# A change to a kernel

A Trainium2 kernel in Tile. Each change is traced through the code before it is run; then its result is given, and at the end why.

## The inputs

From the reference program:

~~~python
D_MODEL = 1024
BATCH = 1
SEQ = 256
DEPTH = 1
MEM_LEN = 256
D_CONV = D_MODEL
CONV_KERNEL = 31
D_SHORT = D_MODEL
SHORT_KERNEL = 3
D_POOL = D_MODEL
POOL_WINDOWS = (2, 4, 8, 16)
N_POOL_GROUPS = 4
POOL_GROUP = D_POOL // N_POOL_GROUPS
N_BRANCHES = 3
D_IN_PROJ = 2 * D_CONV + 3 * D_SHORT + D_POOL + N_BRANCHES * D_MODEL
N_XHEADS = 4
XHEAD_DIM = D_MODEL // N_XHEADS
N_EXPERTS = 32
TOP_K = 4
D_EXPERT = D_MODEL
SWIGLU_LIMIT = 7.0
SWIGLU_ALPHA = 1.702
EXPERT_BLOCK = 128
DEEPNORM_ALPHA = float((2 * DEPTH) ** 0.25)
DEEPNORM_BETA = float((8 * DEPTH) ** -0.25)
LN_EPS = 1e-5
kernel_name = "hybrid_conv_pool_xattn_moe_deepnorm"
~~~

The reference program's inputs, by name, type and shape:

~~~text
x: float32 [1, 256, 1024]
mem: float32 [1, 256, 1024]
mem_ln_g: float32 [1024]
mem_ln_b: float32 [1024]
w_in: float32 [1, 1024, 9216]
b_in: float32 [1, 9216]
conv_a_w: float32 [1, 31, 1024]
conv_a_b: float32 [1, 1024]
ln_a_g: float32 [1, 1024]
ln_a_b: float32 [1, 1024]
w_a_out: float32 [1, 1024, 1024]
b_a_out: float32 [1, 1024]
conv_b_w: float32 [1, 3, 1024]
w_b_out: float32 [1, 1024, 1024]
pool_w: float32 [1, 4, 256, 256]
pool_scale: float32 [1, 1024]
w_mix_out: float32 [1, 1024, 1024]
ln1_g: float32 [1, 1024]
ln1_b: float32 [1, 1024]
w_xq: float32 [1, 1024, 1024]
w_xk: float32 [1, 1024, 1024]
w_xv: float32 [1, 1024, 1024]
w_xo: float32 [1, 1024, 1024]
ln2_g: float32 [1, 1024]
ln2_b: float32 [1, 1024]
router_w: float32 [1, 1024, 32]
router_b: float32 [1, 32]
w_gu: float32 [1, 32, 1024, 2048]
b_gu: float32 [1, 32, 2048]
w_down: float32 [1, 32, 1024, 1024]
b_down: float32 [1, 32, 1024]
ln3_g: float32 [1, 1024]
ln3_b: float32 [1, 1024]
~~~

## The kernel

This version passes the check below. Parts that the changes do not touch are left out, as marked.

~~~python
from contextlib import ExitStack
from collections import deque
import numpy as np
import concourse.bass as bass
import concourse.tile as tile
from concourse import mybir
from concourse.bass import ds
from concourse._compat import with_exitstack
FP = mybir.dt.float32
FR = mybir.dt.float32r
BF = mybir.dt.bfloat16
I32 = mybir.dt.int32
AF = mybir.ActivationFunctionType
OP = mybir.AluOpType
AX = mybir.AxisListType.X
PSUM = bass.MemoryType.PSUM
D = 1024
T = 256
NE = 32
TAPS = 31
CAP = 64
# ... lines 22 to 26 left out
PC = {}
_n = 0
for _name, _w in (("b_in", 72), ("conv_a", 8 * TAPS), ("conv_a_b", 8), ("ln_a_g", 8), ("ln_a_b", 8),
                  ("b_a_out", 8), ("conv_b", 24), ("pool_scale", 8), ("inv", 64), ("mem_g", 8), ("mem_b", 8),
                  ("ln2_g", 8), ("ln2_b", 8), ("router", 256), ("router_b", 32), ("b_gu", 512), ("ln3", 16), ("ln1", 16)):
    PC[_name] = _n
    _n += _w
NPAR = _n
NPAR1 = PC["router"]
# ... lines 36 to 66 left out
UW = 2048
# ... lines 68 to 70 left out
R3, R2, R1 = (f"raw{u % 3}" for u in range(NU - 3, NU))
YS, YN = R1, f"whl{S1}"
NW = NE * 12
FIRST = (("ra0", (0, 1)), ("ra1", (2, 3)), ("rab", (4, 9)), ("re0", (5, 6)), ("re1", (7, 8)), ("C", (10, 11)), ("P", (12, 13)),
         ("raw", (14,)), (f"whl{S3}", (15,)), (f"whl{S2}", (16,)), ("rb", (17,)), ("A", (18, 19)), ("Q", (20, 21)))
WRAP = ("ra0", "ra1", "re0", "re1", "rab", "C", "P", "raw", f"whl{S3}", f"whl{S2}", "rb", "A", "Q")
ONES = ("raw", f"whl{S3}", f"whl{S2}", "rb")
# ... lines 78 to 87 left out
                out.append((h, tuple(range(n, n + w))))
                n += w
    return out
CHUNKS = later_chunks()
assert all(len(c) == 1 or c[0] % 2 == 0 for _, c in CHUNKS)
RE_AT = 106
RE_STEP = 2
EARLY = {u: i for i, u in enumerate(tuple(range(28, 28 + 4 * 10, 4)) + tuple(range(RE_AT, RE_AT + RE_STEP * 8, RE_STEP)))}
RAB_AT = (NU - 11, NU - 10)
C_AT = tuple(range(NU - 8, NU - 4))
P_AT = tuple(range(NU - 4, NU))
SLACK = 4
# ... lines 100 to 106 stand in the diff
HEAD = ((3, 4), (3, 4), (3, 4), (2, 3))
class Paced:
    def __init__(self, engine, clock, key):
        self._e, self._c, self._k = engine, clock, key
    def __getattr__(self, name):
        f = getattr(self._e, name)
        def call(*args, **kw):
            o = kw.get("out", args[0] if args else None)
            n = 1
            for x in o.shape[1:]:
                n *= x
            if self._k == "pe":
# ... lines 119 to 123 left out
            elif self._k == "act":
# ... lines 125 to 137 left out
def trunk(ctx, tc, xT, xn, mem, wd, wm, bdn, par, rows, out, upto=None):
    nc = tc.nc
    clock = {"pe": 6.0, "dve": 4.0, "act": 4.0, "step": 0, "hold": 0}
    POOL, SP = nc.gpsimd, nc.sync
    PE, DVE, ACT = (Paced(e, clock, k) for e, k in ((nc.tensor, "pe"), (nc.vector, "dve"), (nc.scalar, "act")))
    ctx.enter_context(tc.manual_schedule())
    perm = ctx.enter_context(tc.tile_pool(name="perm", bufs=1))
    ringA = ctx.enter_context(tc.tile_pool(name="ringA", bufs=1))
# ... lines 146 to 150 left out
    wp = ctx.enter_context(tc.tile_pool(name="weights", bufs=1))
# ... lines 152 to 158 left out
    raw, whl, whi, wlo = {}, {}, {}, {}
    LOOK = 2
    def load(u):
        raw[u] = wp.tile([128, D], FP, name="raw", tag=f"raw{u % 3}")
        SP.dma_start(out=raw[u], in_=wd[u])
    wpair = wm.rearrange("(n j) p c -> n (j p c)", j=2).rearrange("n (p x) -> n p x", p=128)
    rab = ringA.tile([128, 2, UW], FP, name="rab", tag="rab")
# ... lines 166 to 170 left out
    qt = home("Q", [128, 2, UW], FP, "q_t")
# ... lines 172 to 174 left out
    pieces = (slice(0, 2), slice(2, 5), slice(5, 8))
    SP.dma_start(out=x_raw[:, pieces[0]], in_=xT[:, pieces[0]])
    load(0)
    SP.dma_start(out=x_raw[:, pieces[1]], in_=xT[:, pieces[1]])
    SP.dma_start(out=x_raw[:, pieces[2]], in_=xT[:, pieces[2]])
    load(1)
    pt = perm.tile([128, NPAR], FP, name="par")
    SP.dma_start(out=pt[:, :NPAR1], in_=par[:, :NPAR1])
    load(2)
    memn = ep.tile([128, 2, D], FP, name="memn", tag="e1")
    def mem_load():
        SP.dma_start(out=memn, in_=mem.rearrange("(c p) d -> p c d", p=128))
# ... lines 187 to 206 stand in the diff
    POOL.iota(jp, pattern=[[1, 128]], base=0, channel_multiplier=-1)
    ident = perm.tile([128, 128], FP, name="ident")
    DVE.tensor_scalar(ident, jp, 0.0, None, op0=OP.is_equal)
    ones = perm.tile([128, 128], FP, name="ones")
    DVE.memset(ones, 1.0 / D)
    dummy = perm.tile([128, 1], FP, name="dummy")
    eps = perm.tile([128, 1], FP, name="eps")
    DVE.memset(eps, EPS)
    onesb = perm.tile([128, 128], BF, name="onesb")
    DVE.memset(onesb, 1.0)
    below = perm.tile([128, 128], BF, name="below")
    DVE.tensor_scalar(below, jp, 0.0, None, op0=OP.is_gt)
    slots = perm.tile([128, CAP], FP, name="slots")
    POOL.iota(slots, pattern=[[1, CAP]], base=1, channel_multiplier=0, allow_small_or_imprecise_dtypes=True)
    def split(hi, lo, src):
        ACT.activation(hi, src, AF.Copy)
        DVE.tensor_tensor(lo, src, hi, op=OP.subtract)
# ... lines 224 to 229 left out
    def split_raw(u):
        if u in NATIVE:
            return
        whl[u] = wp.tile([128, 2, D], FR, name="whl", tag=f"whl{SLOT[u]}")
        whi[u], wlo[u] = whl[u][:, 0], whl[u][:, 1]
        split(whi[u], wlo[u], raw[u])
# ... lines 236 to 239 left out
    def ptile(name="pt"):
        return pp.tile([128, 512], FP, name=name, tag="pt", bufs=3)
    def mm_ch(u, hi, lo, rw):
        p = pd()[:, :T]
        if u in NATIVE:
            w = raw[u].rearrange("p (k c) -> p k c", k=8)
# ... lines 246 to 256 left out
    def mm_tok(u, acc, hi, lo, rw, kp, first, last):
        for c in range(2):
            for k in range(2):
                kk = 2 * kp + k
                s, e = first and k == 0, last and k == 1
                ts = slice(c * 128, c * 128 + 128)
                ws = slice(k * 512, k * 512 + 512)
                if u in NATIVE:
                    PE.matmul(acc[c], rw[:, kk, ts], raw[u][:, ws], start=s, stop=e)
                else:
                    PE.matmul(acc[c], hi[:, kk, ts], whi[u][:, ws], start=s, stop=False)
                    PE.matmul(acc[c], lo[:, kk, ts], whi[u][:, ws], start=False, stop=False)
                    PE.matmul(acc[c], hi[:, kk, ts], wlo[u][:, ws], start=False, stop=e)
    def mm_quarter(u, acc, hi, lo, half):
        h = whi[u].rearrange("p (k n) -> p k n", k=4)
        l = wlo[u].rearrange("p (k n) -> p k n", k=4)
        for c in range(2):
            ts = slice(c * 128, c * 128 + 128)
            for k in range(4):
                kk = 4 * half + k
                PE.matmul(acc[c], hi[:, kk, ts], h[:, k, :], start=(kk == 0), stop=False)
                PE.matmul(acc[c], hi[:, kk, ts], l[:, k, :], start=False, stop=False)
                PE.matmul(acc[c], lo[:, kk, ts], h[:, k, :], start=False, stop=(kk == 7))
# ... lines 280 to 285 stand in the diff
        while urgent and clock["dve"] < limit:
            urgent.popleft()()
        while clock["dve"] < limit and conv_step():
            pass
        while bg and clock["dve"] < limit and clock["step"] >= clock["hold"]:
            fn, hold = bg.popleft()
            fn()
            if hold:
                clock["hold"] = clock["step"] + hold
    def flush_bg():
        while conv_step():
            pass
# ... lines 298 to 301 left out
    def at(key, fn):
        later.setdefault(key, []).append(fn)
    def ln_rows(at_, j):
        r = at_.rearrange("p (a d) -> p a d", a=2)
        for a in range(2):
            POOL.dma_start(out=r[:, a, :], in_=rows[2 * j + a:2 * j + a + 1, :].to_broadcast([128, D]))
        return r
    def ln_tiles(n):
        st = perm.tile([128, 2, 2, 6], FP, name=f"st{n}", tag="ln_st")
        mv = perm.tile([128, 2, 2], FP, name=f"mv{n}", tag="ln_mv")
        rs = perm.tile([128, 3, 2], FP, name=f"rs{n}", tag="ln_rs")
        return st, mv, rs
    def ln_part(t, c, h, st):
        DVE.bn_stats(out=st[:, c, h, :], in_=t[:, c, h * 512:(h + 1) * 512])
    def ln_scale(c, st, mv, rs, shift):
        c0, c1 = (c, c + 1) if c is not None else (0, 2)
        for k in range(c0, c1):
            DVE.bn_aggr(out=mv[:, k, :], in_=st[:, k])
        ACT.activation(rs[:, 0, c0:c1], mv[:, c0:c1, 1], AF.Sqrt, bias=eps)
        DVE.reciprocal(rs[:, 1, c0:c1], rs[:, 0, c0:c1])
        if shift:
            DVE.scalar_tensor_tensor(rs[:, 2, c0:c1], mv[:, c0:c1, 0], -1.0, rs[:, 1, c0:c1],
                                     op0=OP.mult, op1=OP.mult)
    def ln_apply(o, t, c, mv, rs, g, b):
        DVE.scalar_tensor_tensor(t[:, c, :], t[:, c, :], mv[:, c, 0:1], g, op0=OP.subtract, op1=OP.mult)
        DVE.scalar_tensor_tensor(o[:, c, :], t[:, c, :], rs[:, 1, c:c + 1], b, op0=OP.mult, op1=OP.add)
    def ln_unit(o, t, c, mv, rs, act):
        if act:
            ACT.activation(o[:, c, :], t[:, c, :], AF.Identity, scale=rs[:, 1, c:c + 1], bias=rs[:, 2, c:c + 1])
        else:
            DVE.tensor_scalar(o[:, c, :], t[:, c, :], mv[:, c, 0:1], rs[:, 1, c:c + 1],
                              op0=OP.subtract, op1=OP.mult)
    def mem_norm(u):
        st, mv, rs = mem_ln = [perm.tile([128] + list(x.shape[1:]), FP, name=f"mem{i}")
                               for i, x in enumerate(ln_tiles(0))]
        def stats(c):
            for h in range(2):
                ln_part(memn, c, h, st)
            DVE.bn_aggr(out=mv[:, c, :], in_=st[:, c])
        def root():
            ACT.activation(rs[:, 0, :], mv[:, :, 1], AF.Sqrt, bias=eps)
        def scale():
            DVE.reciprocal(rs[:, 1, :], rs[:, 0, :])
            DVE.scalar_tensor_tensor(rs[:, 2, :], mv[:, :, 0], -1.0, rs[:, 1, :], op0=OP.mult, op1=OP.mult)
        def turn(j):
            p = ptile("tr").rearrange("p (d t) -> p d t", d=2)
            for c in range(2):
                for d in range(2):
                    k = 2 * j + d
                    PE.transpose(p[:, d, c * 128:(c + 1) * 128], memn[:, c, k * 128:(k + 1) * 128], ident)
# ... lines 352 to 355 left out
            at(("post", u + 12 + j), ev)
        at(("post", u), mem_load)
        at(("post", u + 4), lambda: stats(0))
        at(("post", u + 5), lambda: stats(1))
        at(("post", u + 7), root)
        at(("post", u + 8), scale)
        for c in range(2):
            at(("post", u + 9 + c), lambda c=c: ln_unit(memn, memn, c, mv, rs, True))
        for j in range(4):
            at(("post", u + 11 + j), lambda j=j: turn(j))
    upad = [ep.tile([128, TAPS - 1 + T], FP, name=f"u{i}") for i in range(8)]
    for i in range(8):
        POOL.memset(upad[i][:, :TAPS - 1], 0.0)
# ... lines 369 to 383 left out
    def conv_tap(i, k):
        if (i, k) in prods:
            a = aconv[:, i:i + 2, :]
            DVE.tensor_tensor(a, a, prods.pop((i, k)), op=OP.add)
            return
        for j in (i, i + 1):
            a = aconv[:, j, :]
            DVE.scalar_tensor_tensor(a, upad[j][:, k:k + T], pc("conv_a", j * TAPS + k), a, op0=OP.mult, op1=OP.add)
# ... lines 392 to 394 left out
    def conv_plan():
        while len(active) < 2 and ready:
            active.append(ready.popleft())
        if active:
# ... lines 399 to 402 left out
            elif clock["act"] < clock["pe"] + ASLACK:
# ... lines 404 to 420 left out
    def conv_sum(i):
        if i == 0:
            csum["s"] = upad[0][:, :T]
            DVE.tensor_tensor(csum["s"], aconv[:, 0], aconv[:, 1], op=OP.add)
        else:
            for j in range(2):
                DVE.tensor_tensor(csum["s"], csum["s"], aconv[:, i + j], op=OP.add)
    def ln_a():
# ... lines 429 to 435 left out
        def center():
            for h in range(2):
                s = slice(4 * h, 4 * h + 4)
                DVE.tensor_tensor(aconv[:, s], aconv[:, s], box["p"][:, None, :].to_broadcast([128, 4, T]),
                                  op=OP.subtract)
                ACT.activation(sq[:, s], aconv[:, s], AF.Square)
        def tree():
            DVE.tensor_tensor(sq[:, 0:2], sq[:, 0:2], sq[:, 2:4], op=OP.add)
            DVE.tensor_tensor(sq[:, 4:6], sq[:, 4:6], sq[:, 6:8], op=OP.add)
            DVE.tensor_tensor(sq[:, 0:2], sq[:, 0:2], sq[:, 4:6], op=OP.add)
            DVE.tensor_tensor(sq[:, 0], sq[:, 0], sq[:, 1], op=OP.add)
# ... lines 447 to 453 left out
        def quarter(h):
            s = slice(2 * h, 2 * h + 2)
            DVE.tensor_tensor(aconv[:, s], aconv[:, s], box["r"][:, None, :].to_broadcast([128, 2, T]), op=OP.mult)
            for i in range(2 * h, 2 * h + 2):
                ACT.activation(sq[:, i, :], aconv[:, i, :], AF.Sigmoid, bias=pc("ln_a_b", i), scale=pc("ln_a_g", i))
                DVE.tensor_scalar(box["y"][:, i, :], aconv[:, i, :], pc("ln_a_g", i), pc("ln_a_b", i),
                                  op0=OP.mult, op1=OP.add)
        def finish(h):
            s = slice(2 * h, 2 * h + 2)
            y = box["y"][:, s]
            DVE.tensor_tensor(y, y, sq[:, s], op=OP.mult)
            ACT.activation(an_hi[:, s], y, AF.Copy)
        def rest(h):
            s = slice(2 * h, 2 * h + 2)
            DVE.tensor_tensor(an_lo[:, s], box["y"][:, s], an_hi[:, s], op=OP.subtract)
# ... lines 469 to 483 left out
    wpad = [dp.tile([128, 2, PADW + T], FP, name=f"wp{i}", tag=f"z{i}") for i in (0, 1, 2, 5)]
    for t in wpad:
        POOL.memset(t[:, :, :PADW], 0.0)
# ... lines 487 to 491 left out
    def pool_in(c, p):
        g, j = divmod(c, 2)
# ... lines 494 to 500 left out
        def grow(k, n):
            src, dst = box["src"], wpad[1 + n % 2]
            DVE.tensor_tensor(dst[:, :, PADW:], src[:, :, PADW:], src[:, :, PADW - k:PADW - k + T], op=OP.add)
            box["src"] = dst
        def fin():
            src = box["src"]
            pf = box["pf"] = dp.tile([128, 2, T], FP, name="pf", tag="z4")
            DVE.scalar_tensor_tensor(pf, src[:, :, PADW:], 1.0 / win, cur[:, :, PADW:], op0=OP.mult, op1=OP.subtract)
# ... lines 509 to 511 left out
            DVE.tensor_tensor(pf[:, :, :win], pf[:, :, :win], cur[:, :, PADW:PADW + win], op=OP.subtract)
# ... lines 513 to 536 left out
    POOL.memset(cpt[:, :, :2], 0.0)
# ... lines 538 to 542 left out
    def ev_v(i, p):
        cv = cpt[:, i % 2, :]
        DVE.scalar_tensor_tensor(cv[:, 2:], p, pc("b_in", 32 + i), hold["gc"], op0=OP.add, op1=OP.mult)
        t = hold["c3"] = tmp("c3")
        def taps():
            w = lambda k: pc("conv_b", i * 3 + k)
            ACT.activation(t, cv[:, 0:T], AF.Identity, scale=w(0))
            DVE.scalar_tensor_tensor(t, cv[:, 1:1 + T], w(1), t, op0=OP.mult, op1=OP.add)
            DVE.scalar_tensor_tensor(t, cv[:, 2:2 + T], w(2), t, op0=OP.mult, op1=OP.add)
        pend.append(taps)
    def ev_gate_b(i, p):
        t = tmp("bu")
        DVE.scalar_tensor_tensor(t, p, pc("b_in", 16 + i), hold["c3"], op0=OP.add, op1=OP.mult)
        split_late(bu_hi[:, i, :], bu_lo[:, i, :], t)
    state = {}
    def ev_q(i, p):
        h, j = divmod(i, 2)
        if j == 0:
            state["q", h] = dp.tile([128, 2, T], FP, name="q", tag=f"z{h % 2}")
        ACT.activation(state["q", h][:, j, :], p, AF.Copy, scale=1.0 / 16.0)
# ... lines 563 to 570 left out
        DVE.tensor_reduce(out=mx[:, 0:2], in_=sp, axis=AX, op=OP.max, negate=True)
# ... lines 572 to 578 left out
    def prob_t(h):
        p = ptile("prT").rearrange("p (m t) -> p m t", m=2)
        for mc in range(2):
            for c in range(2):
                PE.transpose(p[:, mc, c * 128:(c + 1) * 128], state["pr", h][:, c, mc * 128:(mc + 1) * 128], ident)
        t = dp.tile([128, 2, T], FP, name="prTs", tag=f"z{4 + h % 2}")
        ACT.activation(t, p, AF.Copy)
# ... lines 586 to 594 left out
    rw = pt[:, PC["router"]:PC["router"] + 256].rearrange("p (k e) -> p k e", k=8)
    spare = pt[:, PC["conv_a"]:PC["conv_a"] + 4 * NE].rearrange("p (b a e) -> p b a e", b=2, a=2)
    swg = spare[:, 0]
    def router_fold():
# ... lines 599 to 602 left out
        DVE.tensor_tensor(rw, rw, pc("ln2_g", 0, 8)[:, :, None].to_broadcast(sh3), op=OP.mult)
        for a, src in enumerate((rw, wb)):
            DVE.tensor_reduce(out=sw[:, a, :], in_=src.rearrange("p k e -> p e k"), axis=AX, op=OP.add)
        state["sw"] = sw
    def router_sums():
        p = ptile("sw")[:, :2 * NE].rearrange("p (a e) -> p a e", a=2)
        PE.matmul(p, ones, state["sw"], start=True, stop=True)
        DVE.tensor_scalar(swg[:, 0, :], p[:, 0, :], float(D), None, op0=OP.mult)
        DVE.scalar_tensor_tensor(swg[:, 1, :], p[:, 1, :], float(D), pc("router_b", 0, NE), op0=OP.mult, op1=OP.add)
    def ln2_stats(c, q):
        DVE.bn_stats(out=state["st2"][:, c, q, :], in_=state["x1"][:, c, q * T:(q + 1) * T])
    def router_turn(j):
        x1 = state["x1"]
        p = pd("tr").rearrange("p (d t) -> p d t", d=2)
        for c in range(2):
            for d in range(2):
                k = 2 * j + d
                PE.transpose(p[:, d, c * 128:(c + 1) * 128], x1[:, c, k * 128:(k + 1) * 128], ident)
        rT = state["rT", j] = dp.tile([128, 2, T], FP, name="rT", tag=f"z{j}")
        ACT.activation(rT[:, 0], p[:, 0], AF.Copy)
        DVE.tensor_copy(out=rT[:, 1], in_=p[:, 1])
# ... lines 624 to 629 left out
    def residual(base, acc, s, c):
        DVE.scalar_tensor_tensor(base[:, c, s], base[:, c, s], ALPHA, acc, op0=OP.mult, op1=OP.add)
    ring = {}
    pools = {}
    waiting = deque()
    def by_partition(to, of):
        to = to.rearrange("p (j f u r) -> p j u f r", j=2, f=2, u=2)
        of = of.rearrange("p (u f r j) -> p j u f r", u=2, f=2, j=2)
        return [(to[:, j], of[:, j]) for j in range(2)]
    def src(n, a, b):
        o = (n % 2) * UW
        return wpair[n // 2, :, o + a:o + b]
    def new_home(h):
        if h == "raw":
            return [wp.tile([128, D], FP, name="ring", tag=t) for t in (R3, R2)]
        pool = ringA if h.startswith("ra") else pools["re"] if h.startswith("re") else pools["rb"] if h == "rb" \
            else wp if h.startswith("whl") else bp
        return pool.tile([128, UW] if h in ONES else [128, 2, UW], FP, name="ring", tag=h)
    homes = {"rab": rab}
    def place(h, n, i):
# ... lines 650 to 652 left out
        if h == "raw":
            ring[n] = t
        else:
            v = t if h in ONES else t[:, i]
            ring[n] = [v[:, k * D:(k + 1) * D] for k in range(2)]
    def half_load(n, k):
        SP.dma_start(out=ring[n][k], in_=src(n, k * D, (k + 1) * D))
    def chunk_load(h, units, fresh=True):
        if fresh:
            homes.pop(h, None)
        for i, n in enumerate(units):
            place(h, n, i)
        if h == "raw" or units[-1] >= NW - 4:
            for n in units:
                for k in range(2):
                    half_load(n, k)
        elif len(units) == 1:
            SP.dma_start(out=homes[h], in_=src(units[0], 0, UW))
        else:
            SP.dma_start(out=homes[h].rearrange("p j c -> p (j c)"), in_=wpair[units[0] // 2])
# ... lines 673 to 675 left out
    def evac(u, kind, arg, p):
        if kind == "in":
            if arg < 8:
                state["pa"] = p
            elif arg < 16:
                i = arg - 8
                sg = sigm(p, arg, tmp("sg"))
                DVE.scalar_tensor_tensor(upad[i][:, TAPS - 1:], state["pa"], pc("b_in", i), sg,
                                         op0=OP.add, op1=OP.mult)
# ... lines 685 to 688 left out
            elif arg < 24:
                ev_gate_b(arg - 16, p)
            elif arg < 32:
                ev_gate_c(arg - 24, p)
            elif arg < 40:
                ev_v(arg - 32, p)
            elif arg < 48:
                pool_in(arg - 40, p)
            elif arg < 56:
                sigm(p, arg, state["sa"][:, arg - 48, :])
            elif arg < 64:
# ... lines 700 to 702 left out
            else:
# ... lines 704 to 706 left out
                DVE.tensor_tensor(m[:, i, :], m[:, i, :], state["t"], op=OP.add)
        elif kind == "xk":
            ACT.activation(state["K"][:, arg, :], p, AF.Copy)
        elif kind == "b_out":
            state["yb"] = p
        elif kind == "a_out":
            t = tmp("ya")
            DVE.scalar_tensor_tensor(t, p, pc("b_a_out", arg), state["sa"][:, arg, :], op0=OP.add, op1=OP.mult)
            DVE.tensor_tensor(m[:, arg, :], m[:, arg, :], t, op=OP.add)
            split_late(state["m_hi"][:, arg, :], state["m_lo"][:, arg, :], m[:, arg, :])
        elif kind == "xq":
# ... lines 718 to 721 left out
    def step(u):
# ... lines 723 to 736 left out
        elif kind == "pool":
            mm_pool(u, arg)
        elif kind == "xr":
            q, half = arg
            if half == 0:
                state["acc", q] = [pd("acc")[:, :T] for _ in range(2)]
            mm_quarter(u, state["acc", q], state["o_hi"], state["o_lo"], half)
            if half:
                for c in range(2):
                    residual(state["x1"], state["acc", q][c], slice(q * T, (q + 1) * T), c)
                    if q == 2 or c == 0:
                        ln2_stats(c, q)
        else:
            kp, h = arg
            if kp == 0:
                state["acc", h] = [pd("acc") for _ in range(2)]
            acc = state["acc", h]
            if kind == "xv":
                if arg == (0, 0):
                    kv = home("P", [128, 2, UW], FP, "kv")
                    state["K"] = kv[:, 0].rearrange("p (k t) -> p k t", k=8)
                    state["V"] = kv[:, 1].rearrange("p (c d) -> p c d", c=2)
                mm_tok(u, acc, state.get("mem_hi"), state.get("mem_lo"), memT, kp, kp == 0, kp == 3)
                if kp == 3:
                    for c in range(2):
                        ACT.activation(state["V"][:, c, h * 512:(h + 1) * 512], acc[c], AF.Copy)
            else:
                hi, lo = (state["m_hi"], state["m_lo"]) if kind == "mix" else (state["o_hi"], state["o_lo"])
                mm_tok(u, acc, hi, lo, None, kp, kp == 0, kp == 3)
                if kp == 3:
                    if h == 0:
                        state["ln"] = ln_tiles(1 if kind == "mix" else 2)
                    for c in range(2):
                        residual(state["x1"], acc[c], slice(h * 512, (h + 1) * 512), c)
                    for c in range(2):
                        if kind == "mix":
                            ln_part(state["x1"], c, h, state["ln"][0])
# ... lines 774 to 778 left out
        for f in later.pop(("post", u), []):
# ... lines 780 to 783 left out
    for h in range(4):
        u = first["xq", 2 * h + 1]
        at(("post", u + 1), lambda h=h: scores(h))
        at(("post", u + HEAD[h][0]), lambda h=h: prob_t(h))
        at(("post", u + HEAD[h][1]), lambda h=h: pv(h))
    def ln1_tail():
        x1, (st, mv, rs) = state["x1"], state["ln"]
        ln_scale(None, st, mv, rs, False)
        for c in range(2):
            DVE.tensor_scalar(x1[:, c, :], x1[:, c, :], mv[:, c, 0:1], rs[:, 1, c:c + 1],
                              op0=OP.subtract, op1=OP.mult)
    def ln1_affine(c):
        x, r = state["x1"][:, c, :], state["rows1"]
        DVE.tensor_tensor(x, x, r[:, 0, :], op=OP.mult)
        DVE.tensor_tensor(x, x, r[:, 1, :], op=OP.add)
    def ln1_transpose(js):
        if 0 in js:
            _, state["x1_hi"], state["x1_lo"] = hi_lo("C", "x1_hl")
        for j in js:
            p = ptile("tr").rearrange("p (d t) -> p d t", d=2)
            for c in range(2):
                for d in range(2):
                    k = 2 * j + d
                    PE.transpose(p[:, d, c * 128:(c + 1) * 128], state["x1"][:, c, k * 128:(k + 1) * 128], ident)
            s = slice(2 * j, 2 * j + 2)
# ... lines 809 to 813 left out
            DVE.tensor_tensor(state["x1_lo"][:, s, :], t, state["x1_hi"][:, s, :], op=OP.subtract)
    at(("post", first["mix", (3, 1)]), ln1_tail)
    for c in range(2):
        at(("post", first["xq", 0] + AFFINE + c), lambda c=c: ln1_affine(c))
    at(("post", first["mix", (1, 0)]), router_fold)
    at(("post", first["mix", (3, 0)]), router_sums)
# ... lines 820 to 824 left out
    at(("post", first["xr", (2, 1)]), lambda: router_early((0, 1), ()))
    at(("post", first["xr", (3, 0)]), lambda: router_early((2,), (0, 1)))
    def mem_split(j):
        if j == 0:
            _, state["mem_hi"], state["mem_lo"] = hi_lo("A", "mem_hl")
        s = slice(2 * j, 2 * j + 2)
        split(state["mem_hi"][:, s], state["mem_lo"][:, s], memT[:, s])
    for j in range(4):
        at(("post", first["mix", (0, 0)] + MEM_H[j]), lambda j=j: mem_split(j))
    def rows2_scale():
        ACT.activation(state["rows2"], state["rows2"], AF.Copy, scale=ALPHA)
    at(("post", first["xq", 6]), rows2_scale)
    def preload(func):
        ACT.activation(dummy, eps, func)
    at(("post", first["xo", (3, 0)]), lambda: preload(AF.Sqrt))
    for back, js in TURNS:
        at(("post", first["xq", 0] - back), lambda js=js: ln1_transpose(js))
    keep_warm(pd("warm"), WARM[0])
# ... lines 843 to 847 left out
    for u in range(NU):
        kind, arg = ORDER[u]
        if u in EARLY:
            n, k = divmod(EARLY[u], 2)
            if k == 0:
                h, us = next((h, us) for h, us in FIRST if n in us)
                place(h, n, us.index(n))
            half_load(n, k)
        for at_, n0, h in ((RAB_AT, 9, "rab"), (C_AT, 10, "C"), (P_AT, 12, "P")):
            if u in at_:
                n, k = divmod(at_.index(u), 2)
                n += n0
                if k == 0:
                    if n0 > 9 and n == n0:
                        homes.pop(h, None)
                    place(h, n, 1 if n == 9 else n - n0)
                half_load(n, k)
# ... lines 865 to 872 stand in the diff
            state["sa"] = sa
        if (kind, arg) == ("a_out", 0):
            flush_bg()
            _, state["m_hi"], state["m_lo"] = hi_lo("C", "m_hl")
        if (kind, arg) == ("mix", (0, 0)):
            early.close()
            pools["re"] = ctx.enter_context(tc.tile_pool(name="ringE", bufs=1, side="right", reuse_waits="tile"))
            state["x1"] = qt[:, 0].rearrange("p (c d) -> p c d", c=2)
            POOL.dma_start(out=state["x1"], in_=xn.rearrange("(c p) d -> p c d", p=128))
        if (kind, arg) == ("mix", (2, 1)):
            state["rows1"] = ln_rows(rab[:, 1], 0)
        if (kind, arg) == ("xq", 0):
# ... lines 885 to 888 left out
    x1, (st, mv, rs) = state["x1"], state["ln"]
# ... lines 890 to 893 left out
    for c in range(2):
        DVE.bn_aggr(out=mv[:, c, :], in_=state["st2"][:, c])
    ACT.activation(rs[:, 0, :], mv[:, :, 1], AF.Sqrt, bias=eps)
    logits = state["lp"][:NE, :T]
    r2 = state["rows2"]
    dense.close()
    pools["rb"] = ctx.enter_context(tc.tile_pool(name="ringB", bufs=1, reuse_waits="tile"))
    mw = ctx.enter_context(tc.tile_pool(name="moew", bufs=1, reuse_waits="tile"))
    lgT = mw.tile([128, 512], FP, name="lgT", tag="hs")[:NE, :T]
    ACT.activation(lgT, logits, AF.Copy)
    mq = ctx.enter_context(tc.tile_pool(name="mpsum", bufs=1, space=PSUM, reuse_waits="tile"))
# ... lines 905 to 907 left out
    for h in ("raw", f"whl{S3}", f"whl{S2}", "rb", "A"):
        chunk_load(*waiting.popleft())
    last_chunk = waiting.popleft()
# ... lines 911 to 913 left out
    def used(n):
        while waiting and holds[waiting[0][0]] <= n:
            h, us = waiting.popleft()
            chunk_load(h, us)
            holds[h] = us[-1]
    yn_t = wp.tile([128, 2, D], FP, name="yn", tag=YN)
    yn = [yn_t[:, c] for c in range(2)]
    DVE.reciprocal(rs[:, 1, :], rs[:, 0, :])
    DVE.scalar_tensor_tensor(rs[:, 2, :], mv[:, :, 0], -1.0, rs[:, 1, :], op0=OP.mult, op1=OP.mult)
    lbase = spare[:, 1]
    for c in range(2):
        DVE.scalar_tensor_tensor(lbase[:, c, :], swg[:, 0, :], rs[:, 2, c:c + 1], swg[:, 1, :], op0=OP.mult, op1=OP.add)
    for c in range(2):
        for q in range(2):
            s = slice(q * 512, q * 512 + 512)
            for o, i_ in by_partition(yn[c][:, s], x1[:, c, s]):
                ACT.activation(o, i_, AF.Identity, scale=rs[:, 1, c:c + 1], bias=rs[:, 2, c:c + 1])
    def misc(name="mi"):
        return mq.tile([128, 512], FP, name=name, tag="mi")
    acc = [[mq.tile([128, 512], FP, name=f"acc{c}{h}") for h in range(2)] for c in range(2)]
    lq = misc("lg")
    keep_warm(acc[0][0], WARM[1])
    for c in range(2):
        PE.transpose(lq[:, c * NE:(c + 1) * NE], lgT[:, c * 128:(c + 1) * 128], ident[:NE, :NE])
# ... lines 938 to 944 left out
    POOL.memset(lgp[:, :, NE:], ABSENT)
    POOL.memset(need[:, :, 4:], ABSENT)
    lg = lgp[:, :, :NE]
    for c in range(2):
        DVE.scalar_tensor_tensor(lg[:, c, :], lq[:, c * NE:(c + 1) * NE], rs[:, 1, c:c + 1], lbase[:, c, :],
                                 op0=OP.mult, op1=OP.add)
    for c in range(2):
        DVE.max(out=m8[:, c, :], in_=lg[:, c, :])
    DVE.tensor_copy(out=need[:, :, :4], in_=m8[:, :, :4])
    for c in range(2):
        DVE.match_replace(rep[:, c, :], need[:, c, :], lgp[:, c, :], CHOSEN)
    selb = rt("selb", BF)
    DVE.tensor_scalar(selb, rep[:, :, :NE], CHOSEN, None, op0=OP.is_equal)
    ngm = rt("ngm", shape=[128, 2])
# ... lines 959 to 965 stand in the diff
    PE.matmul(pq[:, NE:2 * NE], below, selb[:, 1, :], start=False, stop=True)
    PE.matmul(pq[:, 2 * NE:3 * NE], onesb, selb[:, 0, :], start=True, stop=False)
    PE.matmul(pq[:, 2 * NE:3 * NE], onesb, selb[:, 1, :], start=False, stop=True)
    posm = rt("posm")
    DVE.scalar_tensor_tensor(posm, pq[:, :2 * NE].rearrange("p (c e) -> p c e", c=2), 1.0, selb,
                             op0=OP.add, op1=OP.mult)
    gates = rt("gates")
    cnt = rt("cnt", I32, [1, NE + 1])
    cmx = rt("cmx", FP, [1, NE])
    def finish_routing():
        for c in range(2):
            ACT.activation(ex[:, c, :], lg[:, c, :], AF.Exp, bias=ngm[:, c:c + 1])
        preload(AF.Sigmoid)
        DVE.tensor_tensor(ex, ex, selb, op=OP.mult)
        DVE.tensor_reduce(out=left, in_=ex, axis=AX, op=OP.add)
        DVE.reciprocal(left, left)
        DVE.tensor_tensor(gates, ex, left[:, :, None].to_broadcast(sh), op=OP.mult)
        DVE.tensor_copy(out=cnt[:, :NE], in_=cmx)
        DVE.tensor_reduce(out=cmx[:, 0:1], in_=cmx, axis=AX, op=OP.max)
        DVE.tensor_copy(out=cnt[:, NE:], in_=cmx[:, 0:1])
    def hpt():
        return mq.tile([128, 512], FP, name="hp", tag="hp", bufs=2)
    def ypt():
        return mq.tile([128, 512], FP, name="yp", tag="yp")
    def onehot(g):
        s4 = [128, 2, 2, CAP]
        G = mw.tile(s4, FP, name="G", tag="G")
        DVE.tensor_tensor(G, posm[:, :, 2 * g:2 * g + 2][:, :, :, None].to_broadcast(s4),
                          slots[:, None, None, :].to_broadcast(s4), op=OP.is_equal)
        xg = mw.tile([128, 8, 2 * CAP], FP, name="xg", tag="xg")
        return xg, G
    def gather(xg, G, p, k0, n, dve=(1, 3, 5, 7)):
        p = p.rearrange("p (d t) -> p d t", d=4)
        for k in range(k0, k0 + n):
            for c in range(2):
                PE.matmul(p[:, k % 4, :], yn[c][:, k * 128:(k + 1) * 128], G[:, c].rearrange("p a b -> p (a b)"),
                          start=(c == 0), stop=(c == 1))
        for k in range(k0, k0 + n):
            if k not in dve:
                ACT.activation(xg[:, k, :], p[:, k % 4, :], AF.Identity, scale=lnp(0, k), bias=lnp(1, k))
            else:
                DVE.tensor_scalar(xg[:, k, :], p[:, k % 4, :], lnp(0, k), lnp(1, k),
                                  op0=OP.mult, op1=OP.add)
    def spread(g, G):
        s4 = [128, 2, 2, CAP]
        Gg = mw.tile(s4, FP, name="Gg", tag="sg")
        DVE.tensor_tensor(Gg, G, gates[:, :, 2 * g:2 * g + 2][:, :, :, None].to_broadcast(s4), op=OP.mult)
        p = misc("gtp")[:, :T].rearrange("p (c t) -> p c t", c=2)
        for c in range(2):
            PE.transpose(p[:, c, :], Gg[:, c].rearrange("p a b -> p (a b)"), ident)
        GT = mw.tile([128, 2, 128], FP, name="GT", tag="GT")
        ACT.activation(GT, p, AF.Copy)
        return GT
# ... lines 1019 to 1023 left out
    def act_half(hs, bias, act, b):
        hT = misc("hT").rearrange("p (q h t) -> p q h t", q=4, h=2)
        for q in range(4):
            PE.transpose(hT[:, q].rearrange("p a b -> p (a b)"), hs[:, q * 128:(q + 1) * 128], ident)
        hb = mw.tile([128, 512], FP, name="hb", tag="hs").rearrange("p (q h t) -> p q h t", q=4, h=2)
        DVE.tensor_tensor(hb, hT, bias.rearrange("p (q h) -> p q h", h=2)[:, :, :, None]
                          .to_broadcast([128, 4, 2, CAP]), op=OP.add)
# ... lines 1031 to 1034 left out
        DVE.scalar_tensor_tensor(hb[:, :, 1, :], hb[:, :, 1, :], 1.0, hb[:, :, 0, :], op0=OP.add, op1=OP.mult)
        DVE.tensor_tensor(act[:, 4 * b:4 * b + 4, :], hb[:, :, 1, :], sg, op=OP.mult)
    def down(yp, act, w, fs):
        for v, f in zip(w, fs):
            for h in range(2):
                PE.matmul(yp[64 * h:64 * h + 64, :], act[:, f, :], v[:, h * 512:(h + 1) * 512],
                          start=(f == 0), stop=(f == 7))
    def evac_h(hp):
        hs = mw.tile([128, 512], FP, name="hs", tag="hs")
        for o, i_ in by_partition(hs, hp):
            ACT.activation(o, i_, AF.Copy)
        return hs
    def evac_y(ys, yp, po):
        ACT.activation(ys[po:po + 64, 0:512], yp[0:64, :], AF.Copy)
        DVE.tensor_copy(out=ys[po:po + 64, 512:1024], in_=yp[64:128, :])
    def new_ys(name="ys"):
        return wp.tile([128, D], FP, name=name, tag=YS)
    def scatter(GTp, ys, rows_):
        for c in range(2):
            for h in range(2):
# ... lines 1055 to 1067 stand in the diff
            PE.transpose(gp[:NE, c * 128:(c + 1) * 128], gates[:, c, :], ident)
        gT = mw.tile([128, 512], FP, name="gT", tag="hs")[:NE, :T]
# ... lines 1070 to 1076 stand in the diff
        top = nc.values_load(cnt[0:1, NE:NE + 1], **kw)
        wv = wpair.rearrange("(e v) p x -> e v p x", v=6)
        bg = pt[:, PC["b_gu"]:PC["b_gu"] + 512].rearrange("p (e n) -> p e n", e=NE)
        with tc.If(top > CAP):
            with tc.For_i(0, NE, 1) as e:
                ce = nc.values_load(cnt[0:1, ds(e, 1)], **kw)
                for j in range(1, T // CAP):
                    with tc.If(ce > CAP * j):
                        over_block(e, j, wv, bg)
    def over_block(e, j, wv, bg):
        col = mw.tile([128, 20], FP, name="col", tag="col")
        DVE.tensor_scalar(col[:, 0:2], posm[:, :, ds(e, 1)].rearrange("p c e -> p (c e)"), float(-CAP * j), None,
                          op0=OP.add)
        DVE.tensor_copy(out=col[:, 2:4], in_=gates[:, :, ds(e, 1)].rearrange("p c e -> p (c e)"))
        DVE.tensor_copy(out=col[:, 4:20], in_=bg[:, ds(e, 1), :].rearrange("p e n -> p (e n)"))
        G = late(f"whl{S2}", [128, 2, D], "over")[:, 0, :2 * CAP].rearrange("p (c t) -> p c t", c=2)
        s3 = [128, 2, CAP]
        DVE.tensor_tensor(G, col[:, 0:2][:, :, None].to_broadcast(s3), slots[:, None, :].to_broadcast(s3),
# ... lines 1095 to 1098 left out
        for k in range(8):
            for c in range(2):
                PE.matmul(p[:, k, :], yn[c][:, k * 128:(k + 1) * 128], G[:, c], start=(c == 0), stop=(c == 1))
# ... lines 1102 to 1104 left out
        def piece(u, k):
            w = pieces_[:, k]
            o = (u % 2) * UW + k * D
            SP.dma_start(out=w, in_=wv[ds(e, 1), u // 2, :, o:o + D].rearrange("e p c -> (e p) c"))
            return w
        pieces_ = late(f"whl{S3}", [128, 2, D], "over")
# ... lines 1111 to 1116 left out
        yp = ypt()
        for f in range(8):
            down(yp, act, [piece(8 + f // 2, f % 2)], [f])
        Gg = mw.tile(s3, FP, name="Ggo", tag="sg")
        DVE.tensor_tensor(Gg, G, col[:, 2:4][:, :, None].to_broadcast(s3), op=OP.mult)
        p = misc("gto")
        for c in range(2):
            PE.transpose(p[:CAP, c * 128:(c + 1) * 128], Gg[:, c, :], ident)
        GT = mw.tile([CAP, 2, 128], FP, name="GTo", tag="hs")
        ACT.activation(GT, p[:CAP, :T].rearrange("p (c t) -> p c t", c=2), AF.Copy)
        ys = late("raw", [128, D], "over")
        evac_y(ys, yp, 0)
        scatter(GT, ys, CAP)
    def late(h, shape, name="late"):
        pool, tag = (wp, R3) if h == "raw" else (pools["rb"], h) if h == "rb" else (wp, h) if h.startswith("whl") else (bp, h)
        return pool.tile(shape, FP, name=name, tag=tag)
    todo = []
    ys = None
    for e in range(NE):
        g, i = divmod(e, 2)
        n0 = 12 * e
        if e == OVER_AT:
            overflow()
        if e == ROWS3_AT:
            diag = late("rb", [128, 16, 128], "diag")
            for n in range(16):
                DVE.tensor_scalar(diag[:, n, :], ident, pc("ln3", n), float(D), op0=OP.mult, op1=OP.mult)
            r3 = late(f"whl{S2}", [128, 2, D], "rows3")
        xg, G = groups[g]
        xs = lambda kk: xg[:, kk, i * CAP:(i + 1) * CAP]
        act = mw.tile([128, 8, CAP], FP, name="act", tag="act")
        hp0, hp1 = hpt(), hpt()
        def up(hp, b, q):
            n = n0 + 4 * b + q
            up_part(hp, xs, ring[n], (2 * q, 2 * q + 1))
            used(n)
        def dn(q):
            n = n0 + 8 + q
# ... lines 1155 to 1161 stand in the diff
            residual_rows(0)
# ... lines 1163 to 1177 stand in the diff
                if e == ROWS3_AT:
                    a, h = divmod(q, 2)
                    p = ypt()
                    PE.matmul(p, ones, diag[:, 4 * q:4 * q + 4, :].rearrange("p n c -> p (n c)"), start=True, stop=True)
                    ACT.activation(r3[:, a, h * 512:(h + 1) * 512], p, AF.Copy)
        hs0 = evac_h(hp0)
        if e == 0:
            finish_routing()
        for q in range(4):
# ... lines 1187 to 1192 stand in the diff
        hs1 = evac_h(hp1)
        yp = ypt()
        if e == NE - 1:
            act_half(hs1, pc("b_gu", e * 16 + 8, 8), act, 1)
            dn(0)
        else:
            dn(0)
            act_half(hs1, pc("b_gu", e * 16 + 8, 8), act, 1)
        dn(1)
# ... lines 1202 to 1209 stand in the diff
                gather(*groups[g + 1], hpt(), k, 4)
        if e == NE - 1:
# ... lines 1212 to 1224 stand in the diff
            ys = new_ys()
        evac_y(ys, yp, 64 * i)
        if i == 1:
            todo.append(lambda GT=GT, ys=ys: scatter(GT, ys, 128))
    st, mv, rs = ln_tiles(3)
    o3 = late("rb", [128, 2, D], "o3")
    for c in range(2):
        PE.matmul(acc[c][0], GTlo[:, c, :], yl_ys[0:64, :], start=False, stop=True)
        PE.matmul(acc[c][1], GT[64:128, c, :], yl_ys[64:128, :], start=False, stop=True)
    def stats(c, h):
        DVE.bn_stats(out=st[:, c, h, :], in_=acc[c][h])
    def aggr(c):
        DVE.bn_aggr(out=mv[:, c, :], in_=st[:, c])
    def root(c):
        ACT.activation(rs[:, 0, c:c + 1], mv[:, c, 1:2], AF.Sqrt, bias=eps)
    def inverse(c):
        DVE.reciprocal(rs[:, 1, c:c + 1], rs[:, 0, c:c + 1])
    def cols(h):
        return slice(h * 512, (h + 1) * 512)
    def unit(h):
        ACT.activation(o3[:, 0, cols(h)], acc[0][h], AF.Identity, scale=rs[:, 1, 0:1], bias=rs[:, 2, 0:1])
    def on(engine, h, a, op):
        o = o3[:, 0, cols(h)]
        engine.tensor_tensor(o, o, r3[:, a, cols(h)], op=op)
    def store(queue, c, h):
        queue.dma_start(out=out[c * 128:(c + 1) * 128, cols(h)], in_=o3[:, c, cols(h)])
    stats(0, 0)
    stats(0, 1)
    aggr(0)
    root(0)
    stats(1, 0)
    inverse(0)
    DVE.scalar_tensor_tensor(rs[:, 2, 0:1], mv[:, 0, 0:1], -1.0, rs[:, 1, 0:1], op0=OP.mult, op1=OP.mult)
    unit(0)
    stats(1, 1)
    aggr(1)
    root(1)
# ... lines 1262 to 1273 stand in the diff
def col_units(w):
    n = w.shape[1] // 128
    return np.asarray(w).reshape(8, 128, n, 128).transpose(2, 1, 0, 3).reshape(n, 128, 1024)
def row_units(w):
    return {(kp, h): np.ascontiguousarray(
        w[kp * 256:(kp + 1) * 256, h * 512:(h + 1) * 512].reshape(2, 128, 512).transpose(1, 0, 2)).reshape(128, 1024)
        for kp in range(4) for h in range(2)}
def quarter_units(w):
    return {(q, k): np.ascontiguousarray(
        w[k * 512:(k + 1) * 512, q * T:(q + 1) * T].reshape(4, 128, T).transpose(1, 0, 2)).reshape(128, 1024)
        for q in (2, 3) for k in range(2)}
def pack(i):
# ... lines 1286 to 1299 left out
    gu = gu.transpose(0, 5, 1, 3, 2, 4, 6).reshape(NE, 8, 128, UW)
    dn = f["w_down"][0].reshape(NE, 4, 2, 128, 1024).transpose(0, 1, 3, 2, 4).reshape(NE, 4, 128, UW)
    wm = np.concatenate([gu, dn], axis=1).reshape(NE * 12, 128, UW)
# ... lines 1303 to 1309 left out
    par = np.concatenate([
# ... lines 1311 to 1313 left out
        col(f["ln2_g"][0], 8), col(f["ln2_b"][0], 8),
        f["router_w"][0].reshape(8, 128, NE).transpose(1, 0, 2).reshape(128, 256),
        np.broadcast_to(f["router_b"][0], (128, NE)),
        f["b_gu"][0].reshape(NE, 2, 2, 4, 128).transpose(4, 0, 2, 3, 1).reshape(128, 512),
        col(f["ln3_g"][0], 8), col(f["ln3_b"][0], 8), col(f["ln1_g"][0], 8), col(f["ln1_b"][0], 8)], axis=1)
    rows = np.stack([f["ln1_g"][0], f["ln1_b"][0], f["ln2_g"][0], f["ln2_b"][0]])
    return [("xT", xT), ("xn", x), ("mem", mem), ("wd", wd), ("wm", wm), ("bdn", f["b_down"][0]),
            ("par", par), ("rows", rows)]
def kernel(**inputs):
# ... lines 1323 to 1330 left out
    args.append(nc.dram_tensor("out_0", (T, D), FP, kind="ExternalOutput").ap())
# ... lines 1332 to 1334 left out
    return r.results[0]["out_0"].reshape(1, T, D)
~~~

## The check

Each version is built for the chip and then run in the instruction-level simulator with its race detector on. The run must end, and the outputs must be finite and agree with the reference within bounds. A version can fail by a data race, a semaphore race, a deadlock, NaN or inf, wrong values, a read of memory that it has not written, or a refusal by the build. The simulator fills memory that was never written with NaN and refuses most reads of bytes that still belong to an earlier tile. Tile gives a tile its slot at its first write; tiles of one tag take their slots in the order in which the code first writes them, while other ready work may be reordered; a deadlock over slots is found when the kernel is built.

## Change 1, to the kernel above

~~~diff
--- before.py
+++ after.py
@@ -100,7 +100,8 @@
 AHEAD = 3
 ASLACK = 0
 EARLY_BG = True
-OVER_AT, ROWS3_AT = 14, 18
+OVER_AT, ROWS3_AT = 16, 18
+BIAS_AT = 12
 MEM_AT = 8
 WARM = (38, 8, 20, 12)
 TREE_HOLD = 2
@@ -187,20 +188,22 @@
     lnp_t = perm.tile([128, 2, 2, 2, 2], FP, name="lnp")
     def lnp(a, k):
         return lnp_t[:, a, k // 4, k % 2, k // 2 % 2:k // 2 % 2 + 1]
-    def paired_params(what, i):
-        u, j = divmod(i, 2)
+    stage = ringA.tile([128, 2, UW], FP, name="stage", tag="ra0")
+    PAIRED = (("b_gu", 512, stage[:, 0, :1024].rearrange("p (j c) -> p j c", j=2)),
+              ("ln2_g", 16, stage[:, 1, :32].rearrange("p (j c) -> p j c", j=2)))
+    def paired_load(u):
         half = slice(64 * u, 64 * u + 64)
         with nc.allow_non_contiguous_dma("a few small vectors"):
-            if what == 0:
-                b = PC["b_gu"]
-                to = pt[half, b:b + 512].rearrange("p (x j y) -> p x j y", j=2, y=4)[:, :, j]
-                of = par.rearrange("(r j) c -> j r c", j=2)[j][:, b:b + 512].rearrange("r (x u y) -> r x u y", u=2, y=4)[:, :, u]
-                SP.dma_start(out=to, in_=of)
-            else:
-                for a in range(2):
-                    to = lnp_t[half, a, j]
-                    of = rows[2 + a].rearrange("(q u f r j) -> u q r f j", q=2, u=2, f=2, r=64, j=2)[u, j]
-                    SP.dma_start(out=to, in_=of)
+            for name, n, to in PAIRED:
+                SP.dma_start(out=to[half], in_=par.rearrange("(r j) c -> r j c", j=2)[:, :, PC[name]:PC[name] + n])
+    def paired_params(u):
+        half = slice(64 * u, 64 * u + 64)
+        b = PC["b_gu"]
+        DVE.tensor_copy(out=pt[half, b:b + 512].rearrange("p (x j y) -> p j x y", j=2, y=4),
+                        in_=PAIRED[0][2][half].rearrange("p j (x u y) -> p j x u y", u=2, y=4)[:, :, :, u])
+        for a in range(2):
+            DVE.tensor_copy(out=lnp_t[half, a].rearrange("p q f j -> p j q f"),
+                            in_=PAIRED[1][2][half].rearrange("p j (a q u f) -> p j a q u f", a=2, q=2, u=2)[:, :, a, :, u])
     def pc(name, j, n=1):
         return pt[:, PC[name] + j:PC[name] + j + n]
     jp = dp.tile([128, 128], I32, name="jp", tag="z5")
@@ -280,6 +283,9 @@
     def keep_warm(p, n):
         for _ in range(n):
             nc.tensor.matmul(p[:, :128], onesb, onesb, start=True, stop=True)
+    def claim(p):
+        for q in range(4):
+            nc.tensor.matmul(p[:, q * 128:(q + 1) * 128], onesb, onesb, start=(q == 0), stop=False)
     bg = deque()
     later = {}
     def run_bg(limit):
@@ -865,8 +871,10 @@
         if u == 12:
             SP.dma_start(out=pt[:, NPAR1:PC["b_gu"]], in_=par[:, NPAR1:PC["b_gu"]])
             SP.dma_start(out=pt[:, PC["ln3"]:], in_=par[:, PC["ln3"]:])
-        if 14 <= u < 22:
-            paired_params(*divmod(u - 14, 4))
+        if u in (13, 14):
+            paired_load(u - 13)
+        if u in (20, 22):
+            at(("post", u), lambda u=u: paired_params((u - 20) // 2))
         if (kind, arg) == ("pool", 0):
             m = ep.tile([128, 8, T], FP, name="m", tag="e1")
         if (kind, arg) == ("in", 48):
@@ -959,7 +967,9 @@
     left = rt("left", shape=[128, 2])
     DVE.tensor_scalar(ngm, m8[:, :, 0], -1.0, None, op0=OP.mult)
     ex = rt("ex")
-    keep_warm(acc[0][0], WARM[2])
+    for c in range(2):
+        for h in range(2):
+            claim(acc[c][h])
     pq = misc("pos")
     PE.matmul(pq[:, 0:NE], below, selb[:, 0, :], start=True, stop=True)
     PE.matmul(pq[:, NE:2 * NE], onesb, selb[:, 0, :], start=True, stop=False)
@@ -1055,13 +1065,12 @@
                 PE.matmul(acc[c][h], GTp[:rows_, c, :], ys[:rows_, h * 512:(h + 1) * 512], start=False, stop=False)
     groups = {0: onehot(0)}
     DVE.tensor_copy(out=cmx, in_=pq[0:1, 2 * NE:3 * NE])
-    bd = wp.tile([NE, D], FP, name="bd", tag=YS)
-    POOL.dma_start(out=bd, in_=bdn)
     def residual_rows(c):
-        ln_apply(x1, x1, c, mv, rs, r2[:, 0, :], r2[:, 1, :])
-    def acc_residual(c):
+        t = x1[:, c, :]
+        DVE.scalar_tensor_tensor(t, t, mv[:, c, 0:1], r2[:, 0, :], op0=OP.subtract, op1=OP.mult)
         for h in range(2):
-            PE.matmul(acc[c][h], ident, x1[:, c, h * 512:(h + 1) * 512], start=True, stop=False)
+            s = slice(h * 512, (h + 1) * 512)
+            DVE.scalar_tensor_tensor(acc[c][h], t[:, s], rs[:, 1, c:c + 1], r2[:, 1, s], op0=OP.mult, op1=OP.add)
     def acc_bias():
         gp = misc("gT")
         for c in range(2):
@@ -1070,7 +1079,7 @@
         ACT.activation(gT, gp[:NE, :T], AF.Copy)
         for c in range(2):
             for h in range(2):
-                PE.matmul(acc[c][h], gT[:, c * 128:(c + 1) * 128], bd[:, h * 512:(h + 1) * 512],
+                PE.matmul(acc[c][h], gT[:, c * 128:(c + 1) * 128], bd[:NE, h * 512:(h + 1) * 512],
                           start=False, stop=False)
     def overflow():
         kw = dict(min_val=0, max_val=T, skip_runtime_bounds_check_because="a count of tokens")
@@ -1155,7 +1164,7 @@
             down(yp, act, ring[n], (2 * q, 2 * q + 1))
             used(n)
         if e == 0:
-            keep_warm(acc[0][0], WARM[3])
+            keep_warm(hp0, WARM[3])
             banks = [ypt(), misc("xgp"), hp1]
             def first(k):
                 gather(xg, G, banks[k % 3], k, 1, (3, 5, 7))
@@ -1163,15 +1172,13 @@
             residual_rows(1)
             first(0)
             first(1)
+            chunk_load(*last_chunk)
             for k in range(8):
                 up_part(hp0, xs, [ring[k // 2][k % 2]], [k])
                 if k < 6:
                     first(k + 2)
                 if k % 2:
                     used(k // 2)
-            for c in range(2):
-                acc_residual(c)
-            chunk_load(*last_chunk)
         else:
             for q in range(4):
                 up(hp0, 0, q)
@@ -1187,6 +1194,8 @@
             up(hp1, 1, q)
             if q == 1:
                 act_half(hs0, pc("b_gu", e * 16, 8), act, 0)
+            if q == 2 and e == 1:
+                GT = spread(g, G)
             if e == NE - 1:
                 c, h = divmod(q, 2)
                 PE.matmul(acc[c][h], GT[0:64, c, :], ys[0:64, h * 512:(h + 1) * 512], start=False, stop=False)
@@ -1202,8 +1211,10 @@
         for f in todo:
             f()
         todo = []
-        if i == 0:
+        if i == 0 and e:
             GT = spread(g, G)
+        elif i == 0:
+            pass
         elif g + 1 < NE // 2:
             groups[g + 1] = onehot(g + 1)
             for k in (0, 4):
@@ -1212,13 +1223,15 @@
             GTlo = mw.tile([128, 2, 2, CAP], FP, name="GTlo", tag="G").rearrange("p c a b -> p c (a b)")[:64]
             DVE.tensor_copy(out=GTlo, in_=GT[64:128])
         dn(2)
-        if e == 0:
+        if e == BIAS_AT:
+            bd = late("raw", [128, D], "bd")
+            POOL.dma_start(out=bd[:NE], in_=bdn)
+        if e == BIAS_AT + 2:
             acc_bias()
         dn(3)
         if e == NE - 1:
             yl_ys = mw.tile([128, 512], FP, name="yl_ys", tag="hs")
-            ACT.activation(yl_ys[:, :T], yp[:, :T], AF.Copy)
-            DVE.tensor_copy(out=yl_ys[:, T:], in_=yp[:, T:])
+            ACT.activation(yl_ys, yp, AF.Copy)
             preload(AF.Sqrt)
             break
         if i == 0:
@@ -1262,12 +1275,12 @@
     unit(1)
     on(POOL, 0, 0, OP.mult)
     on(POOL, 0, 1, OP.add)
-    on(POOL, 1, 0, OP.mult)
     DVE.scalar_tensor_tensor(acc[1][0], acc[1][0], mv[:, 1, 0:1], r3[:, 0, cols(0)], op0=OP.subtract, op1=OP.mult)
     inverse(1)
     DVE.scalar_tensor_tensor(acc[1][1], acc[1][1], mv[:, 1, 0:1], r3[:, 0, cols(1)], op0=OP.subtract, op1=OP.mult)
     for h in range(2):
         DVE.scalar_tensor_tensor(o3[:, 1, cols(h)], acc[1][h], rs[:, 1, 1:2], r3[:, 1, cols(h)], op0=OP.mult, op1=OP.add)
+    on(DVE, 1, 0, OP.mult)
     on(DVE, 1, 1, OP.add)
     for k in ((1, 0), (0, 0), (1, 1), (0, 1)):
         store(nc.scalar if k in ((0, 0), (1, 1)) else SP, *k)
~~~

### Trace

1. The diff, in order.
   - Constants: `OVER_AT` goes from 14 to 16, and `BIAS_AT = 12` is new.
   - Small parameters: a `stage` tile `[128, 2, UW]` in ringA tag `ra0`; `paired_load(u)` makes two SP DMAs per half; `paired_params(u)` makes three DVE copies into `pt` and `lnp_t`.
   - `claim(p)`: four PE matmuls over one accumulator bank.
   - Schedule: loads at u = 13 and 14, copies at post 20 and 22.
   - Routing: `claim` on four `acc` banks replaces `keep_warm(acc[0][0], WARM[2])`.
   - Residual: DVE writes it into `acc`; `acc_residual` goes; `bd` moves from tag YS to `late("raw")`.
   - `keep_warm(hp0, ...)`; `last_chunk` is loaded earlier; `spread` for group 0 moves to e = 1; `acc_bias` moves to e = 14.
   - Tail: one ACT copy for `yl_ys`; one multiply moves from POOL to DVE.

2. Is `stage` free of `ra0`'s later users? `FIRST` gives `ra0` units (0, 1), and `EARLY` starts at u = 28, where `place` takes a new tile and `half_load` writes it. The last reader of `stage` is the DVE copy at post 22. The later tile's first write is ordered behind that release, and its code comes later. Size agrees: `new_home("ra0")` also has `[128, 2, UW]`. No growth of the tag.

3. Source columns. `PAIRED` reads 512 columns from `b_gu` and 16 from `ln2_g`. In the `PC` list `ln2_g` (8) is followed by `ln2_b` (8), so 16 columns hold both. `par` is a DRAM input, so the reads do not depend on the `pt` loads. Closed.

4. Shapes of the DMA. Destination: `stage[:, 0, :1024].rearrange("p (j c) -> p j c", j=2)` is `[128, 2, 512]`, and `to[half]` is `[64, 2, 512]`, with axes r, j, c. Source: `par.rearrange("(r j) c -> j r c", j=2)[:, :, PC[name]:PC[name] + n]` is `[2, 64, 512]`, with axes j, r, c. The first two axes are exchanged. The second entry has `[64, 2, 16]` against `[2, 64, 16]`. The old code used the same rearrangement but indexed `[j]` first, leaving `[64, ...]` on both sides; the new line drops that index.

5. Could the exchange be harmless? If the two sides were merely walked in flat order, destination (p, j) would take flat row m = 2p + j, and the source's flat row m is par row 2(m mod 64) + m // 64.
   - First trip, p = 0, j = 0: m = 0, par row 0, as wanted.
   - p = 0, j = 1: m = 1, par row 2; wanted row 1.
   - p = 32, j = 0: m = 64, par row 1; wanted row 64.
   - Last, p = 63, j = 1: m = 127, par row 127, as wanted.

   So expert biases and the ln2 gain and shift would be permuted over partitions. Does the consumer undo it? The `tensor_copy` keeps p and picks j as `p j x y`, with no partition move, so nothing undoes it.

6. Is the unequal pair accepted at all? Every fully printed DMA whose shapes can be formed has equal shapes on both sides, with explicit reshapes to get there: `homes[h].rearrange("p j c -> p (j c)")` against `wpair[...]`, and `.rearrange("e p c -> (e p) c")` against a `[128, 1024]` piece. Whether a builder check would compare an operand pair `[64, 2, 512]` and `[2, 64, 512]` axis by axis is not known here. The Trainium skill does not say whether the builder compares them. Either a refusal at build or the permutation of step 5 follows; both are failures, on every schedule.

7. The DVE copies themselves. Out: `pt[half, b:b+512]` as `p j x y` is `[64, 2, 64, 4]`. In: `p j x u y` with x = 64, indexed at u, is `[64, 2, 64, 4]`. For `lnp_t[half, a]`, `p q f j -> p j q f` is `[64, 2, 2, 2]`, and the input `p j a q u f` indexed at a and u is `[64, 2, 2, 2]`. Both start at partition 0 or 64 on both sides. Legal, and column index 4q + 2u + f agrees with the old `(q u f r j)` order.

8. Claimed banks. `claim` issues start on q = 0, clearing the bank's bits and setting columns 0..127; q = 1..3 without start find clear bits, overwrite and set them. All 512 columns end with bits set. DVE then writes the residual into `acc[c][h]`; the Trainium skill's PSUM page states that VectorE writes neither set nor clear the bits, so later `start=False` matmuls add onto that data. The DVE instruction's tensor inputs `t[:, s]` and `r2[:, 1, s]` are SBUF and the output is fp32 in PSUM. `residual_rows(1)` is issued in e = 0, before the first scatter or bias. `acc[0][0]` is no longer used by `keep_warm` after `claim`, since the e = 0 call moved to `hp0`. Closed.

9. `keep_warm(hp0, WARM[3])` comes before `up_part(hp0, ...)`, both on PE in program order. Whether `up_part` opens its group with start is left out. `hp0` is already the bank for that e, so no slot changes.

10. `spread` for group 0. At e = 0 it is skipped; at e = 1, after q = 2 of the second half, `GT = spread(g, G)` runs with g = 0 and G from `groups[0]`. `onehot(1)`, which reuses tag `G`, comes later in e = 1. The gates are finished in e = 0. The first use of GT is the lambda appended at the end of e = 1. For e = 2 the old place applies. Closed.

11. `bd`. `late("raw")` at e = 12 takes tag R3 and is read at e = 14 by `acc_bias` over rows `:NE`, which `bdn` fills. `overflow` takes the same tag at e = 16, after that read. Whether the ring has left `raw` by e = 12 depends on `later_chunks`, mostly left out; no finding rests there.

12. Tail. `yl_ys` gets one full-width ACT copy `[128, 512]`, equal shapes. `on(DVE, 1, 0, OP.mult)` precedes `on(DVE, 1, 1, OP.add)` and follows `unit(1)`; both work on `o3[:, 0, cols(1)]`. Same arithmetic.

13. Weighing. The one certain fault is the DMA in `paired_load`: its two sides have exchanged leading axes. It is met while the kernel is being traced, at u = 13, before anything runs. The likelier form is a refusal for unequal shapes; were it accepted, biases and ln2 parameters would land on wrong partitions and the values would be finite but wrong. The forecast is a build refusal, with wrong values as the second possibility.

Verdict before the run: the build refuses it (chance of passing: 4 in 100).

### Result

The version passed the check. It also gave the right result on a Trainium2 chip.

## Why change 1 passed

A near version deadlocked:

~~~text
DeadlockException: Deadlock detected!
Tile over_6702 (needed by I-6533, BassTileConditionalBlock from kernel.py::1089) is waiting for a slot of tag 'raw1' of pool 'weights' (bufs=1); all of that tag's slots are held by bd_6388.
If the tiles on a line above must be live at the same time, raise bufs= for their tag or give some of them another tag.
  line 1346, in kernel: with tile.TileContext(nc) as tc:
~~~

From that version to this one:

~~~diff
--- before.py
+++ after.py
@@ -101,5 +101,5 @@
 ASLACK = 0
 EARLY_BG = True
-OVER_AT, ROWS3_AT = 14, 18
+OVER_AT, ROWS3_AT = 16, 18
 BIAS_AT = 12
 MEM_AT = 8
@@ -1232,6 +1232,5 @@
         if e == NE - 1:
             yl_ys = mw.tile([128, 512], FP, name="yl_ys", tag="hs")
-            ACT.activation(yl_ys[:, :T], yp[:, :T], AF.Copy)
-            DVE.tensor_copy(out=yl_ys[:, T:], in_=yp[:, T:])
+            ACT.activation(yl_ys, yp, AF.Copy)
             preload(AF.Sqrt)
             break
@@ -1277,5 +1276,4 @@
     on(POOL, 0, 0, OP.mult)
     on(POOL, 0, 1, OP.add)
-    on(POOL, 1, 0, OP.mult)
     DVE.scalar_tensor_tensor(acc[1][0], acc[1][0], mv[:, 1, 0:1], r3[:, 0, cols(0)], op0=OP.subtract, op1=OP.mult)
     inverse(1)
@@ -1283,4 +1281,5 @@
     for h in range(2):
         DVE.scalar_tensor_tensor(o3[:, 1, cols(h)], acc[1][h], rs[:, 1, 1:2], r3[:, 1, cols(h)], op0=OP.mult, op1=OP.add)
+    on(DVE, 1, 0, OP.mult)
     on(DVE, 1, 1, OP.add)
     for k in ((1, 0), (0, 0), (1, 1), (0, 1)):
~~~

The tightest place is the one slot of tag `raw1`, which `late("raw", ...)` takes from pool `weights` (bufs=1). `bd = late("raw", [128, D], "bd")` takes it in trip e = 12, and `acc_bias()` reads it in trip e = 14, after `dn(2)`. In `over_block`, `ys = late("raw", [128, D], "over")` wants the same slot.

`overflow()` is called at the top of a trip, under `if e == OVER_AT:`. With 16, the block comes two trips after the last read of `bd`, so the slot can be released before the block needs it.

The near version had `OVER_AT` = 14. There the block was traced at the top of trip 14, ahead of `acc_bias` in that same trip. The block waited for the slot, while the matmuls that would release it stood later in the code. The message names this: tile `over_6702`, needed by a `BassTileConditionalBlock`, waits for `raw1`, held by `bd_6388`. In the kernel before the change 14 was safe because `bd` had tag `YS` and `acc_bias` ran in e = 0.

The rule comes from the message: a tag with bufs=1 cannot hold two tiles that must live at once.

The trace in hindsight. Step 4 went wrong, and steps 5, 6 and 13 rest on it. It took the added source as `"(r j) c -> j r c"`. That is the removed line's pattern; the added line prints `in_=par.rearrange("(r j) c -> r j c", j=2)`. Its shape after the slice is `[64, 2, n]`, equal to `to[half]`, so partition r and index j receive `par` row 2r + j, in both halves. No refusal and no permutation follow. Comparing the added line with the removed one character by character would have shown this.

The forecast fault is therefore absent from the passing version; its correct result on the chip agrees.

Step 11 reached the deciding order, `acc_bias` at e = 14 and `overflow` at e = 16, but gave it no weight and did not ask what 14 would have done. Step 8 holds: `claim` sets the bits of all 512 columns before DVE writes the residual, and by the Trainium skill's PSUM page a matmul without `first_mm` adds onto engine-written data where the bit is set.

To carry over. When a tile moves to a shared tag with bufs=1 under `manual_schedule`, check that its last reader stands in the code before the next tile of that tag is needed, counting a conditional block as one unit at its place in the loop body. Before building a fault on an access pattern, reread the pattern on the added line.
